# A change to a kernel

A Trainium2 kernel in raw Bass. Each change is traced through the code before it is run; then its result is given, and at the end why.

## The inputs

From the reference program:

~~~python
D_MODEL = 1024
BATCH = 1
SEQ = 512
DEPTH = 1
CHUNK = 64
D_MIX = D_MODEL
D_LRU = D_MIX // 2
LRU_BLOCKS = 8
LRU_BLOCK = D_LRU // LRU_BLOCKS
CONV_WIDTH = 4
LRU_C = 8.0
GLA_HEADS = 4
GLA_DV = (D_MIX - D_LRU) // GLA_HEADS
GLA_DK = GLA_DV // 2
GLA_K = GLA_HEADS * GLA_DK
GLA_V = GLA_HEADS * GLA_DV
GATE_RANK = 16
GATE_TAU = 16.0
D_FF = ((8 * D_MODEL // 3 + 255) // 256) * 256
EPS = 1e-6
SPLIT_SIZES = (D_LRU, D_LRU, GLA_K, GLA_K, GLA_V, GLA_V, GATE_RANK)
P_IN = sum(SPLIT_SIZES)
SPLIT_IDX = tuple(int(v) for v in np.cumsum(SPLIT_SIZES)[:-1])
DEPTH_2 = 2
N_A_LAYERS = DEPTH_2 // 2
N_B_LAYERS = DEPTH_2 - N_A_LAYERS
RMS_EPS = 1e-6
RET_HEADS = 4
RET_QK_DIM = D_MODEL // RET_HEADS
RET_V_DIM = 2 * D_MODEL // RET_HEADS
RET_CHUNK = 128
RET_IN = 2 * RET_HEADS * RET_QK_DIM + 2 * RET_HEADS * RET_V_DIM
FFN_HIDDEN = ((8 * D_MODEL + 3 * 256 - 1) // (3 * 256)) * 256
NSA_HEADS = 16
NSA_GROUPS = 4
NSA_REP = NSA_HEADS // NSA_GROUPS
NSA_HEAD_DIM = 64
def setup_inputs(seed=0):
    out = dict(first_inputs(seed))
    for name, value in second_inputs(seed + 1).items():
        if name != "x":
            out[name + "_2"] = value
    return out
def setup_inputs(seed=0):
    import zlib
    import numpy as np
    out = dict(_drawn_inputs(seed))
    spreads = {}
    factors = {'lru_ba': 8.0, 'lru_bi': 8.0}
    for name, (base, spread) in spreads.items():
        noise = np.random.default_rng([zlib.crc32(name.encode()), seed]).standard_normal(out[name].shape)
        drawn = base * np.exp(spread * noise) if base else spread * noise
        out[name] = __import__('jax').numpy.asarray(drawn.astype(out[name].dtype))
    for name, factor in factors.items():
        out[name] = (out[name] * factor).astype(out[name].dtype)
    return out
~~~

## The kernel

This version passes the check below. Parts that the changes do not touch are left out, as marked.

~~~python
from contextlib import ExitStack
import math
import concourse.bass as bass
import numpy as np
from concourse import mybir
F32 = mybir.dt.float32
F32R = mybir.dt.float32r
ACT = mybir.ActivationFunctionType
ALU = mybir.AluOpType
AX_X = mybir.AxisListType.X
S = 512
EPS = 1e-6
# ... lines 13 to 33 left out
class Plan:
    def __init__(self):
        self.units, self.first, self.bank, self._turn = [], {}, {}, 0
    def turn(self):
# ... lines 38 to 40 left out
    def tile(self, name, m, bank=None):
        kt = K_TILES[name]
        self.first[name, m] = len(self.units)
        self.bank[name, m] = self.turn() if bank is None else bank
        for k in range(0, kt, 8):
            self.units.append((name, m, k * 128, min(8, kt - k) * 128))
    def tokens(self, name, c):
        self.first[name, c] = len(self.units)
        for tt in range(4):
            self.bank[name, c, tt] = self.turn()
# ... lines 51 to 55 left out
def plan():
# ... lines 57 to 70 left out
    for h in range(4):
# ... lines 72 to 74 left out
        for j in range(4):
            p.bank["scores", h, j] = p.turn()
        for m in range(4, 8):
            p.tile("ret_t", 8 * h + m)
    for m in range(8):
        p.tile("ret_out", m)
    ffn(2)
# ... lines 82 to 90 stand in the diff
    ffn(3)
    return p
class Signal:
    def __init__(self, sem):
# ... lines 95 to 97 left out
    def did(self, *keys):
        self.count += 1
        for key in keys:
            self.value[key] = self.count
        return self.sem
    def at(self, key):
        return self.sem, self.value[key] if self.known else 1
# ... lines 105 to 107 left out
def build(nc, D, out):
    p = plan()
    n_units = len(p.units)
    with ExitStack() as ctx:
        def sem(name):
            return ctx.enter_context(nc.semaphore(name))
        def sb(name, shape, dt=F32, stack=ctx):
            return stack.enter_context(nc.sbuf_tensor(name, shape, dt))
        XT = sb("XT", [128, 8, S])
        AH = sb("AH", [128, 8, S], F32R)
        AL = sb("AL", [128, 8, S], F32R)
# ... lines 119 to 124 left out
        ACC = sb("ACC", [128, S])
        SQ = [sb(f"SQ{i}", [128, S]) for i in range(2)]
        T = [sb(f"T{i}", [128, S]) for i in range(4)]
        vec = sb("vec", [128, NVEC])
        small = sb("small", [128, 64])
# ... lines 130 to 132 left out
        sums = sb("sums", [128, 4])
        sb("origin", [128, 96])
        BANK = [ctx.enter_context(nc.psum_tensor(f"bank{i}", [128, 512], F32)) for i in range(8)]
# ... lines 136 to 174 left out
        with ExitStack() as ar:
            TT = [sb(f"TT{i}", [128, 4, S], stack=ar) for i in range(2)]
            KHH = sb("KHH", [128, 8, S], F32R, ar)
            KLL = sb("KLL", [128, 8, S], F32R, ar)
            VS = sb("VS", [128, 4, 512], stack=ar)
            GT = sb("GT", [128, 4, 48], stack=ar)
            KCH = sb("KCH", [128, 4, 32], F32R, ar)
            KCL = sb("KCL", [128, 4, 32], F32R, ar)
            VC = sb("VC", [128, 4, 64], stack=ar)
            with ExitStack() as ac:
                CK = sb("CK", [128, 4, S], stack=ac)
                X2 = sb("X2", [128, 16, 124], stack=ac)
                W1 = sb("W1", [128, 16, 256], stack=ac)
# ... lines 188 to 195 stand in the diff
            CM = sb("CM", [128, 3, 8], stack=ar)
        NSS, NPT = len(SS), len(PT)
        CS8, CD8 = T[0][:, 0:256], T[0][:, 256:512]
        PC = [T[1][:, 256 * i:256 * i + 256] for i in range(2)]
# ... lines 200 to 210 left out
        s_tt = [sem(f"s_tt{i}") for i in range(2)]
# ... lines 212 to 217 left out
        free_a, lru_a, gla_a, gate_a, hid_a, ret_a, kv_a, exped, turned = (
            signal(n) for n in ("free_a", "lru_a", "gla_a", "gate_a", "hid_a", "ret_a", "kv_a", "exped", "turned"))
        w_low, x_low, added, inverse, stream = (signal(n) for n in ("w_low", "x_low", "added", "inverse", "stream"))
        free_v, lru_v, gla_v, gate_v, hid_v, ret_v, kv_v, scaled, weighed, set_v = (
            signal(n) for n in ("free_v", "lru_v", "gla_v", "gate_v", "hid_v", "ret_v", "kv_v", "scaled", "weighed",
                                "set_v"))
        zeroed = signal("zeroed")
        def freed(key):
            by = [s for s in (free_a, free_v, scaled, stream, gla_v, x_low) if key in s.value]
            return (by or [free_v])[0].at(key)
        score_bank = {}
# ... lines 229 to 234 left out
        ab, ee, sden, ss, s2, pol, mx = (small[:, 4 * i:4 * i + 4] for i in range(7))
        cneg, cpos = small[:, 28:32], small[:, 32:36]
        eps = small[:, 63:64]
        gain2, once, twice, both = small[:, 36:44], small[:, 44:48], small[:, 48:52], small[:, 52:56]
        ZT, msk = T[0], T[3]
        SUM2, SQ2 = T[0], (T[2], T[1])
        ROWS = [slice(tt * 128, (tt + 1) * 128) for tt in range(4)]
        ORDER = (0, 3, 1, 2)
        TURN_BANKS = (2, 3, 6)
# ... lines 244 to 253 stand in the diff
            for f in range(3):
                e.dma_start(XT[:, f, :], D["xT"][:, f * S:(f + 1) * S]).then_inc(s_x[f], 16)
                weights(e, f)
# ... lines 257 to 270 left out
        def pool_program(e):
            e.memset(bd[:, :, :], 0.0).then_inc(zeroed.did("bd"))
            e.wait_ge(*zeroed.at("bd"))
            for i, name in enumerate(("lru_wa", "lru_wi")):
                for half in range(2):
                    rows = slice(64 * half, 64 * half + 64)
                    e.dma_start(bd[rows, 4 * i:4 * i + 4, rows],
# ... lines 278 to 297 left out
            for g in range(2):
                e.wait_ge(*free_v.at(("att", GROUP * g + GROUP - 1)))
                bias_table(e, g + 2)
        def bias_table(e, g):
            src = bass.AP(D["scratch"].tensor, 4 * g * 640, [[1, 128], [640, 4], [1, 512]])
            e.dma_start(TT[g % 2][:, :, :], src).then_inc(s_tt[g % 2], 16)
        def tensor_program(e):
            tenant = {}
            def enter(b, key):
                if tenant.get(b) is not None:
                    e.wait_ge(*freed(tenant[b]))
                tenant[b] = key
            def part(name, m, kk, x, ready=None, passes=(0, 1, 2)):
                kt, k, u = K_TILES[name], kk % 8, p.first[name, m] + kk // 8
                b, w, sl = p.bank[name, m], u % W_SLOTS, slice(k * 128, (k + 1) * 128)
                for n in passes:
                    if n == 0:
                        if kk == 0:
                            enter(b, (name, m))
                        if k == 0:
                            e.wait_ge(*w_high.at(u))
                        if ready:
                            e.wait_ge(*ready[0](kk))
                    elif n == 1 and ready:
                        e.wait_ge(*ready[1](kk))
                    elif n == 2 and k == 0:
                        e.wait_ge(*w_low.at(u))
                    wt, xx = (WH[w], x[0]) if n == 0 else (WH[w], x[1]) if n == 1 else (WL[w], x[0])
                    t = e.matmul(BANK[b][:, :], wt[:, sl], xx[:, slot(kk) if name == "nsa_out" else kk, :],
                                 start=kk == 0 and n == 0,
                                 stop=kk == kt - 1 and n == 2)
                    if n == 2 and kk == kt - 1:
                        t.then_inc(matmul.did(("unit", u), (name, m)))
                    elif n == 2 and k == 7:
                        t.then_inc(matmul.did(("unit", u)))
            def tile(name, m, x, ready=None):
                for kk in range(K_TILES[name]):
                    part(name, m, kk, x, ready)
# ... lines 336 to 351 left out
            def tokens(name, c, x):
                key = (name, c)
                for q in range(4):
                    u = p.first[key] + q
                    w = u % W_SLOTS
                    for tt in range(4):
# ... lines 358 to 360 left out
                        for k in range(2):
                            kk, sl = 2 * q + k, slice(k * 512, (k + 1) * 512)
# ... lines 363 to 374 left out
            def pair_sums(st, f):
# ... lines 376 to 378 left out
                if q == 0:
                    enter(4, ("sums", st))
                    e.wait_ge(*set_v.at("ones"))
# ... lines 382 to 424 left out
            A = (AH, AL)
# ... lines 426 to 461 left out
            def gla_update():
                for pr in range(2):
                    e.wait_ge(*free_a.at(("kt", pr)))
                    for c in range(8):
                        tt, row = c // 2, 64 * (c % 2)
                        b = 4 + 2 * pr + c % 2
                        if pr == 0 and c % 2 == 0:
                            e.wait_ge(*free_a.at(("w_in_v", 0, tt)))
# ... lines 470 to 478 left out
            def gla_out(pr):
                e.wait_ge(*gla_v.at(("state", pr, 7)))
                e.wait_ge(*free_v.at(("w_in_t", 8 + pr)))
                for hh in range(2):
# ... lines 483 to 486 left out
                    t.then_inc(matmul.did(("o", 2 * pr + hh)))
            def gla_sums(pr):
                if pr == 0:
                    enter(4, "gla")
                for h in (2 * pr, 2 * pr + 1):
                    e.wait_ge(*free_a.at(("o", h)))
# ... lines 493 to 540 left out
            for h in range(4):
# ... lines 542 to 574 left out
                for j in range(4):
                    e.wait_ge(*free_v.at(("scores", h, j)))
                    e.wait_ge(*free_a.at(("ret_v", h, j)))
# ... lines 578 to 603 left out
            def hidden(i):
                for ht in range(2):
                    enter(4 + ht, ("hidden", i, ht))
                    if ht == 0:
                        e.wait_ge(s_w1, 16 * (i + 1))
                        e.wait_ge(*kv_v.at(("x2", i)))
# ... lines 610 to 613 left out
            def compressed(i):
                b = 6 + i
                enter(b, ("cmp", i))
                if i == 0:
                    e.wait_ge(s_w2, 16)
                e.wait_ge(*free_a.at(("hidden", i, 1)))
# ... lines 620 to 627 left out
                t.then_inc(matmul.did(("cmp", i)))
# ... lines 629 to 631 left out
            tile("nsa_t", 8, A, q_split)
            hidden(1)
            compressed(1)
            tile("nsa_t", 0, A)
            enter(6, "gates")
            e.wait_ge(*kv_a.at("sigmoid"))
# ... lines 638 to 644 stand in the diff
                used[what] += 1
                score_bank[key] = b
                enter(b, key)
                return BANK[b]
            def small_scores(f):
                g = f // 2
                b = next_bank("score", (0, 1), ("small", f))
# ... lines 652 to 659 stand in the diff
                        e.matmul(out_at, q, KCH[:, g, :], start=True, stop=False)
                        t = e.matmul(out_at, q, KCL[:, g, :], start=False, stop=True)
                t.then_inc(matmul.did(("small", f)))
            def scores(s):
                f, i, hh, br = STEPS[s]
# ... lines 665 to 670 stand in the diff
                e.matmul(b[:, 0:keys], q, KHH[:, 4 * br + g, 0:keys], start=True, stop=False)
                e.matmul(b[:, 0:keys], q, KLL[:, 4 * br + g, 0:keys], start=False, stop=True).then_inc(
                    matmul.did(("att", s)))
            def small_turn(f):
                b = next_bank("turn", TURN_BANKS, ("small turn", f))
                e.wait_ge(*weighed.at(("small", f)))
                for hh in range(2):
                    t = e.transpose(b[:, 128 * hh:128 * hh + 128], CD8[:, 128 * hh:128 * hh + 128], ident[:, :])
                t.then_inc(matmul.did(("small turn", f)))
            def turn(s):
                b = next_bank("turn", TURN_BANKS, ("turn", s))
                e.wait_ge(*weighed.at(s))
# ... lines 683 to 727 stand in the diff
            for m in range(4, 8):
                tile("nsa_out", m, K)
            row_sums("nsa_out")
            spread("nsa_out", rstok)
# ... lines 732 to 734 left out
        def scalar_program(e):
            prepared = [0]
            def ahead(u):
                while prepared[0] <= min(u, n_units - 1):
# ... lines 739 to 744 left out
                    e.activation(WH[v % W_SLOTS][:, 0:n], RAW[v % RAW_SLOTS][:, 0:n], ACT.Copy).then_inc(w_high.did(v))
            def before(name, m):
                ahead(p.first[name, m] + LOOK)
# ... lines 748 to 750 left out
            def high(st, f, gain):
                e.activation(AH[:, f, :], XT[:, f, :], ACT.Copy, scale=V(gain, f)).then_inc(x_high.did((st, f)))
            def square_for_pair(st, f):
# ... lines 754 to 758 left out
                e.activation(SQ[f % 2][:, :], XT[:, f, :], ACT.Square).then_inc(squared.did((st, f)))
            def square_for_sum(st, f, src, *more):
                if f > 2:
                    e.wait_ge(*added.at((st, f - 2)))
                e.activation(SQ[f % 2][:, :] if f else ACC[:, :], src, ACT.Square).then_inc(
                    squared.did((st, f)), *more)
            def root(st, src, n, count, after):
                e.wait_ge(*after)
                e.activation(rtok[:, 0:n], src[:, 0:n], ACT.Sqrt, bias=eps, scale=1.0 / count).then_inc(
                    rooted.did(st))
            def from_bank4(st, n=4, count=1024):
                e.wait_ge(*matmul.at(("sums", st)))
                e.activation(rtok[:, 0:n], BANK[4][:, 0:n], ACT.Sqrt, bias=eps, scale=1.0 / count).then_inc(
                    free_a.did(("sums", st)))
            def fourth(name, m, st, squares):
# ... lines 774 to 777 left out
                else:
                    e.wait_ge(*free_v.at(("sums", st)))
                    e.activation(rtok[:, 0:4], sums[:, 0:4], ACT.Sqrt, bias=eps, scale=1.0 / 1024).then_inc(
# ... lines 781 to 792 left out
            e.wait_ge(*set_v.at("eps"))
# ... lines 794 to 796 left out
            e.activation(ee, ab, ACT.Exp, scale=-1.0).then_inc(lru_a.did("ee"))
# ... lines 798 to 807 left out
            def lru_decay(f):
                y, r, g, a, tt = LB[f % 2]
                e.wait_ge(*free_a.at(("lru_a", f)))
                if f == 0:
                    e.wait_ge(*lru_v.at("cneg"))
                e.activation(a[:, :], r[:, :], ACT.Exp, scale=cneg[:, f:f + 1]).then_inc(lru_a.did(("a", f)))
                e.activation(tt[:, :], r[:, :], ACT.Tanh, scale=cpos[:, f:f + 1]).then_inc(lru_a.did(("t", f)))
# ... lines 815 to 821 left out
            for f in range(2):
# ... lines 823 to 825 left out
                e.wait_ge(*free_a.at(("zf", f)))
                e.activation(EG[:, f, :], BC[:, f, :], ACT.Abs).then_inc(gla_a.did(("abs", f)))
                e.wait_ge(*gla_a.at(("abs", f)))
                e.activation(EG[:, f, :], EG[:, f, :], ACT.Exp, scale=-1.0).then_inc(gla_a.did(("exp", f)))
# ... lines 830 to 835 left out
            for f in range(2):
                e.wait_ge(*gla_v.at(("bc", f)))
                e.activation(DG[:, f, :], BC[:, f, :].rearrange("p (c t) -> p c t", t=64)[:, :, 63], ACT.Exp,
                             scale=1.0 / 16).then_inc(gla_a.did(("decay", f)))
                e.wait_ge(*gla_v.at(("df", f)))
                e.activation(EG[:, f, :], EG[:, f, :], ACT.Exp, scale=1.0 / 16).then_inc(gla_a.did(("kexp", f)))
# ... lines 842 to 845 left out
            for f in range(2):
                e.wait_ge(*matmul.at(("kt", f)))
                e.activation(KT[:, :, f * 128:(f + 1) * 128], BANK[6 + f][:, :].rearrange("p (a b) -> p a b", b=128),
                             ACT.Copy).then_inc(free_a.did(("kt", f)))
            before_tokens("w_in_v", 0)
            lru_gates(2)
            for tt in range(4):
# ... lines 853 to 855 left out
                e.activation(VG[:, tt, :], BANK[p.bank["w_in_v", 0, tt]][:, :], ACT.Copy,
                             scale=rstok[:, tt:tt + 1]).then_inc(free_a.did(("w_in_v", 0, tt)))
# ... lines 858 to 861 left out
            def gla_take(pr):
                for h in (2 * pr, 2 * pr + 1):
# ... lines 864 to 868 left out
                    e.activation(OG[h], BANK[6 + h % 2][:, :], ACT.Copy, scale=V("gla_norm")).then_inc(
                        gla_a.did(("og", h)))
                    e.activation(SQ[h % 2][:, :], BANK[6 + h % 2][:, :], ACT.Square).then_inc(free_a.did(("o", h)))
# ... lines 872 to 875 left out
            def lru_high(f):
                e.wait_ge(*gate_v.at(("lru", f)))
                e.activation(MH[:, 4 + f, :], XP[f % 2][:, 0:S], ACT.Copy).then_inc(hid_a.did(("m", 4 + f)))
            def head_high(h):
                e.wait_ge(*gate_v.at(("gla", h)))
                e.activation(MH[:, h, :], T[h][:, :], ACT.Copy).then_inc(hid_a.did(("m", h)))
# ... lines 882 to 897 left out
            e.activation(rtok[:, 0:16], BANK[4][:, 0:16], ACT.Sqrt, bias=eps, scale=1.0 / 128).then_inc(
# ... lines 899 to 936 left out
            def hidden_high(n, j):
                e.wait_ge(*gate_v.at((n, j)))
                e.activation(HH[n][:, j, :], T[2 * (j % 2)][:, :], ACT.Copy).then_inc(hid_a.did((n, j)))
            def branch_out(name, st, key, f):
# ... lines 941 to 944 left out
                e.activation(SQ[f % 2][:, :] if f else ACC[:, :], BANK[b][:, :], ACT.Square).then_inc(
                    squared.did((st, f)))
                e.activation(M[key][:, f, :], BANK[b][:, :], ACT.Copy).then_inc(free_a.did((name, f)))
# ... lines 948 to 960 left out
            e.wait_ge(*set_v.at("gain2"))
            for f in range(8):
                three_units("ffn1_out", f)
                e.wait_ge(*free_v.at(("ffn1_out", f)))
                e.activation(AH[:, f, :], XT[:, f, :], ACT.Copy, scale=gain2[:, f:f + 1]).then_inc(
# ... lines 966 to 969 left out
                e.activation(SQ2[f % 2][:, :] if f else SUM2[:, :], XT[:, f, :], ACT.Square,
                             scale=V("final_norm", f)).then_inc(squared.did(("gained", f)))
            opening_ahead("ret_t")
            e.wait_ge(*matmul.at(("sums", "end1")))
            e.activation(rtok[:, 0:4], BANK[4][:, 0:4], ACT.Sqrt, bias=eps, scale=1.0 / 1024).then_inc(
                rooted.did("end1"))
            e.wait_ge(*inverse.at("twice"))
            e.activation(rtok[:, 4:8], twice, ACT.Sqrt, bias=eps, scale=1.0 / 1024).then_inc(rooted.did("ret"))
            for h in range(4):
# ... lines 979 to 981 left out
                for tt in range(4):
# ... lines 983 to 985 left out
                    e.activation(VR[:, tt, :], BANK[p.bank["ret_v", h, tt]][:, :], ACT.Copy,
                                 scale=rstok[:, tt:tt + 1]).then_inc(free_a.did(("ret_v", h, tt)))
                before("ret_t", 8 * h + 4)
                for et in range(4):
# ... lines 990 to 992 left out
                    e.activation(OR[:, et, :], BANK[4 + et][:, :], ACT.Copy).then_inc(free_a.did(("or", h, et)))
                ret_silu(e, h, 0)
                before("ret_t", 8 * h + 5)
                for et in range(4):
                    e.wait_ge(*free_a.at(("or", h, et)))
# ... lines 998 to 1004 left out
                for et in range(4):
                    k = 4 * h + et
                    e.wait_ge(*gate_v.at(("ret", k)))
                    e.activation(RH[:, k, :], T[et][:, :], ACT.Copy).then_inc(hid_a.did(("r", k)))
# ... lines 1009 to 1022 left out
            def halves(own_key, t, half, own, other, *waits):
                rows, rest = slice(64 * half, 64 * half + 64), slice(64 - 64 * half, 128 - 64 * half)
                if other is None:
                    e.activation(own[rows], t[rows], ACT.Copy).then_inc(kv_a.did(own_key))
                    return
                e.activation(own[rows], t[rows], ACT.Copy).then_inc(kv_a.did((own_key, "own")))
                e.activation(other[rest], t[rows], ACT.Copy).then_inc(kv_a.did(own_key))
# ... lines 1030 to 1035 left out
            before_tokens("kv_v", 0)
            for tt in range(4):
                e.wait_ge(*matmul.at(("kv_v", 0, tt)))
                e.activation(VS[:, tt, :], BANK[p.bank["kv_v", 0, tt]][:, :], ACT.Copy,
                             scale=rstok[:, tt:tt + 1]).then_inc(free_a.did(("kv_v", 0, tt)))
            for f in range(8):
                high("q", f, "mix_pre1")
            def hidden_act(i):
                for ht in range(2):
                    e.wait_ge(*matmul.at(("hidden", i, ht)))
                    if i == 1 and ht == 0:
                        e.wait_ge(*matmul.at(("cmp", 0)))
                    e.activation(HC[:, ht, :], BANK[4 + ht][:, 0:124], ACT.Silu).then_inc(
                        free_a.did(("hidden", i, ht)))
            hidden_act(0)
            e.wait_ge(*matmul.at(("cmp", 0)))
            e.wait_ge(*set_v.at("kc"))
            e.activation(KCH[:, :, 0:31], BANK[6][:, 0:128].rearrange("p (g n) -> p g n", g=4)[:, :, 0:31],
                         ACT.Copy).then_inc(kv_a.did("kc"))
            before("nsa_t", 8)
            e.wait_ge(*free_v.at(("nsa_t", 8)))
            e.activation(T[3][0:48, :], T[3][0:48, :], ACT.Sigmoid).then_inc(kv_a.did("sigmoid"))
            hidden_act(1)
            def query_high(n):
                g = n // 2
                e.wait_ge(*free_v.at(("nsa_t", n)))
                if g > 1:
                    e.wait_ge(*matmul.at(("att", GROUP * (g - 1) - 1)))
                for half in range(2):
                    halves(("q", 2 * n + half), T[2 + n % 2], half, QHL[g % 2][:, 2 * (n % 2) + half, :], None)
            before("nsa_t", 0)
# ... lines 1067 to 1086 stand in the diff
                    _, i, hh, br = STEPS[s]
                    u, scores = s // 4, SS[s % NSS][:, 0:128 * (i + 1)]
                    e.wait_ge(*free_v.at(("att", s)))
                    if s % 4 == 0 and u >= 4:
# ... lines 1091 to 1106 stand in the diff
            before("nsa_out", 0)
            ahead(p.first["nsa_out", 2] + LOOK + 1)
            for f in range(8):
# ... lines 1110 to 1123 left out
        def vector_program(e):
# ... lines 1125 to 1132 left out
            def before(name, m):
                ahead(p.first[name, m] + LOOK)
# ... lines 1135 to 1146 left out
            def add_pair(st, q):
                e.wait_ge(*squared.at((st, 2 * q + 1)))
                e.tensor_tensor(SQ[1][:, :], SQ[1][:, :], SQ[0][:, :], ALU.add).then_inc(added.did((st, q)))
            def add_square(st, f):
# ... lines 1151 to 1153 left out
                e.tensor_tensor(ACC[:, :], ACC[:, :], SQ[f % 2][:, :], ALU.add).then_inc(added.did((st, f)))
# ... lines 1155 to 1176 left out
            e.memset(ones[:, :], 1.0).then_inc(set_v.did("ones"))
            e.memset(eps, EPS).then_inc(set_v.did("eps"))
            e.wait_ge(s_const, 32)
            e.tensor_tensor(gain2, V("final_norm", 0, 8), V("mix_pre0", 0, 8), ALU.mult).then_inc(set_v.did("gain2"))
            for i in range(2):
                e.memset(XP[i][:, 0:3], 0.0).then_inc(set_v.did(("xp", i)))
# ... lines 1183 to 1193 left out
            e.memset(msk[:, :], 1.0).then_inc(set_v.did("msk1"))
            e.wait_ge(*set_v.at("msk1"))
            e.memset(msk[:, 0:S:64], 0.0).then_inc(set_v.did("msk"))
            def lru_evac(f):
                if f < 2:
                    e.wait_ge(*set_v.at(("xp", f)))
# ... lines 1200 to 1212 left out
            def lru_decay(f):
                y, r, g, a, tt = LB[f % 2]
                e.wait_ge(*free_a.at(("lru_i", f)))
# ... lines 1216 to 1275 left out
            for f in range(2):
# ... lines 1277 to 1282 left out
                if f == 0:
                    e.wait_ge(*set_v.at("msk"))
# ... lines 1285 to 1419 left out
            def post_norm(st, key, post, to):
                def scale(f):
# ... lines 1422 to 1447 left out
            e.tensor_tensor(twice, BANK[4][:, 4:8], once, ALU.mult).then_inc(free_v.did(("sums", "end1")))
# ... lines 1449 to 1477 left out
            for h in range(4):
# ... lines 1479 to 1510 left out
                invert(("head", h), rso, 4, free_a.at(("sums", ("head", h))))
# ... lines 1512 to 1534 left out
            invert("ret_out", rstok, 4, free_a.at(("sums", "ret_out")))
            stream_in("f2", *post_norm("ret_out", "ret", "mix_post0", "f2"), "ffn_pre0")
            ffn_in(2, "f2", False)
            branch_sums("ffn2_out", "end2")
            opening_ahead("kv_t")
            invert("end2", rstok, 4, free_a.at(("sums", "end2")))
            stream_in("kv", *post_norm("end2", 2, "ffn_post0", "kv"), "kv_norm")
            fourth("kv_t", 3, "kv", False)
            for k in (KCH, KCL):
                e.memset(k[:, :, :].bitcast(F32), 0.0).then_inc(set_v.did("kc"))
            e.memset(VC[:, :, :], 0.0).then_inc(set_v.did("vc"))
            def kv_tile(n):
                if n < 4:
                    if n == 0:
                        e.wait_ge(*free_v.at("kv"))
                    scaled_out(CK[:, n, :], "kv_t", n)
                    return
                t = T[n % 4]
                before("kv_t", n)
                scaled_out(t[:, :], "kv_t", n)
                for half in range(2):
                    k = 4 * (n // 2 - 2) + 2 * (n % 2) + half
                    own, rest = slice(64 * half, 64 * half + 64), slice(64 - 64 * half, 128 - 64 * half)
                    e.wait_ge(*kv_a.at((("k", k), "own")))
                    e.wait_ge(*free_v.at(("kv_t", n)))
                    e.tensor_tensor(KLL[own, k, :], t[own], KHH[own, k, :], ALU.subtract)
                    e.tensor_tensor(KLL[rest, k, :], t[own], KHH[own, k, :], ALU.subtract).then_inc(
                        kv_v.did(("k", k)))
            def windows(i):
                for g in range(4):
                    e.wait_ge(*free_v.at(("kv_t", 2 * i + g // 2)))
                    for par in range(2):
# ... lines 1567 to 1570 left out
                        e.tensor_copy(X2[64 * par:64 * par + 64, :, 31 * g:31 * g + 31], win).then_inc(
                            kv_v.did(("pairs", i)))
                pe = V("pe_k" if i == 0 else "pe_v", 0, 16).rearrange("p (l o) -> p l o", o=1)
                e.wait_ge(*kv_v.at(("pairs", i)))
                e.tensor_tensor(X2[:, :, :], X2[:, :, :], pe.broadcast_to([128, 16, 124]), ALU.add).then_inc(
                    kv_v.did(("x2", i)))
# ... lines 1577 to 1581 left out
            before_tokens("kv_v", 0)
# ... lines 1583 to 1585 left out
            e.wait_ge(*kv_a.at("kc"))
            e.tensor_tensor(KCL[:, :, 0:31], BANK[6][:, 0:128].rearrange("p (g n) -> p g n", g=4)[:, :, 0:31],
                            KCH[:, :, 0:31], ALU.subtract).then_inc(free_v.did(("cmp", 0)))
            before("nsa_t", 8)
            e.wait_ge(*matmul.at(("nsa_t", 8)))
            e.wait_ge(*kv_a.at(("k", 7)))
            e.tensor_tensor(T[3][0:48, :], BANK[p.bank["nsa_t", 8]][0:48, :], RS[0:48, :], ALU.mult).then_inc(
                free_v.did(("nsa_t", 8)))
            e.wait_ge(*matmul.at(("cmp", 1)))
            e.wait_ge(*set_v.at("vc"))
            for i in range(4):
                e.tensor_copy(VC[32 * i:32 * i + 31, :, :],
                              BANK[7][0:31, 0:256].rearrange("p (g d) -> p g d", g=4)).then_inc(free_v.did(("cmp", 1)))
            def query(n):
                g, t = n // 2, T[2 + n % 2]
                e.wait_ge(*matmul.at(("nsa_t", n)))
                e.scalar_tensor_tensor(t[:, :], BANK[p.bank["nsa_t", n]][:, :], 0.125, RS[:, :], ALU.mult,
                                       ALU.mult).then_inc(free_v.did(("nsa_t", n)))
                for half in range(2):
                    own, rest = slice(64 * half, 64 * half + 64), slice(64 - 64 * half, 128 - 64 * half)
                    q = QHL[g % 2][:, 2 * (n % 2) + half, :]
                    e.wait_ge(*kv_a.at(("q", 2 * n + half)))
                    e.wait_ge(*free_v.at(("nsa_t", n)))
                    e.tensor_tensor(q[rest], t[own], q[own], ALU.subtract).then_inc(kv_v.did(("q", 2 * n + half)))
            before("nsa_t", 0)
            query(0)
            e.wait_ge(*matmul.at("gates"))
            e.tensor_copy(GT[:, :, :], BANK[6][:, 0:192].rearrange("p (a b) -> p a b", a=4)).then_inc(
                free_v.did("gates"))
# ... lines 1615 to 1625 stand in the diff
            top, total, weight = (CM[:, n, :].rearrange("p (a b) -> p a b", a=2) for n in range(3))
            def over_keys(t):
                return bass.AP(t.tensor, t.offset, [*t.ap, [0, 32]])
            def gates_of(f, i, br, n, step):
                g = GT[:, i, 6 * f + br:6 * f + br + 1]
                return bass.AP(g.tensor, g.offset, [g.ap[0], [3, 2], [step, n]])
# ... lines 1632 to 1639 stand in the diff
                    e.wait_ge(*weighed.at(("shifted", f - 1)))
                for i in range(4):
                    row, k = TT[g % 2][:, r, :], 7 + 8 * i
                    bias = bass.AP(row.tensor, row.offset + 128 * i + 96, [row.ap[0], [512, 2], [-16, k]])
                    e.tensor_tensor(small[:, :, i, 0:k], b[:, :, i, 0:k], bias, ALU.add).then_inc(
# ... lines 1645 to 1650 stand in the diff
                e.scalar_tensor_tensor(shifted, over_keys(top), GUARD, small, ALU.max, ALU.subtract).then_inc(
                    weighed.did(("shifted", f)))
            def small_weights(f):
                e.wait_ge(*exped.at(("small", f)))
                e.tensor_reduce(total, shifted, AX_X, ALU.add).then_inc(weighed.did(("total", f)))
                e.wait_ge(*weighed.at(("total", f)))
                if f == 0:
                    e.wait_ge(*set_v.at("gates"))
                e.scalar_tensor_tensor(weight, total, TINY, gates_of(f, 0, 0, 4, 48), ALU.max, ALU.mult).then_inc(
# ... lines 1660 to 1665 stand in the diff
                f, i, hh, br = STEPS[s]
# ... lines 1667 to 1672 stand in the diff
                e.tensor_tensor_reduce(SS[s % NSS][:, 0:keys], BANK[score_bank["att", s]][:, 0:keys], bias, -1.0,
                                       -GUARD, ALU.add, ALU.min, NM[:, s % 8:s % 8 + 1]).then_inc(
                    free_v.did(("att", s)))
            def weights_of(u):
                f, i, _, _ = STEPS[4 * u]
                sums4, c = (t[:, u % 4, :].rearrange("p (a b) -> p a b", a=2) for t in (SM, CF))
                e.wait_ge(*exped.at(4 * u + 3))
                if u == 0:
                    e.wait_ge(*set_v.at("gates"))
                if u >= 4:
                    e.wait_ge(*weighed.at(4 * u - 13))
                e.scalar_tensor_tensor(c, sums4, TINY, gates_of(f, i, 1, 2, 1), ALU.max, ALU.mult).then_inc(
                    weighed.did(("over", u)))
                e.wait_ge(*weighed.at(("over", u)))
                e.reciprocal(c, c).then_inc(weighed.did(("weights", u)))
            def weigh(s):
                _, i, hh, br = STEPS[s]
                u, n = s // 4, 2 * hh + br
# ... lines 1691 to 1716 stand in the diff
                if f > 2:
                    before("nsa_out", f)
                if 0 < f < 7:
                    add_square("nsa_out", f)
            opening_ahead("ffn3_in")
            invert("nsa_out", rstok, 4, free_a.at(("sums", "nsa_out")))
# ... lines 1723 to 1725 left out
            invert("end3", rstok, 4, free_a.at(("sums", "end3")))
            scale, update = post_norm("end3", 3, "ffn_post1", "out")
            for f in range(8):
                scale(f)
# ... lines 1730 to 1738 left out
        def _(eng):
            sync_program(eng)
        @block.scalar
        def _(eng):
            scalar_program(eng)
        @block.vector
        def _(eng):
            vector_program(eng)
        @block.tensor
        def _(eng):
            tensor_program(eng)
        @block.gpsimd
        def _(eng):
            pool_program(eng)
def feature_tiles(w, columns=None):
# ... lines 1754 to 1826 left out
    d["kv_v"] = token_tiles(w[:, np.r_[768:1024, 1280:1536]])
    w = a["nsa_w_in_2"][0]
    d["nsa_t"] = feature_tiles(w)
# ... lines 1830 to 1848 left out
~~~

## The check

Each version is built for the chip and then run in the instruction-level simulator with its race detector on. The run must end, and the outputs must be finite and agree with the reference within bounds. A version can fail by a data race, a semaphore race, a deadlock, NaN or inf, wrong values, a read of memory that it has not written, or a refusal by the build. The simulator fills memory that was never written with NaN and refuses most reads of bytes that still belong to an earlier tile. The race detector takes semaphore waits and drains, with what follows from them, as order. Queue order serves between TensorE's matmuls and transposes, except in the row-tile case below; on another engine it does not order a compute instruction's write after an earlier compute instruction's read, whatever the distance. It also counts as data races, when nothing orders them, two engines on one PSUM bank and 32-partition quadrant, reads included; two matmuls from different row tiles of one tiling mode into one bank and quadrant; and two Pool instructions in which different Q7 cores both read or both write the same 16 partitions, the cores being counted from each operand's start partition. A wait on an engine's compute instruction covers its earlier compute instructions. Most reads of SBUF or PSUM bytes last written under another tensor's name are refused, padding included.

## Change 1, to the kernel above

~~~diff
--- before.py
+++ after.py
@@ -82,9 +82,9 @@
     for m in range(8):
         p.tile("kv_t", m)
     p.tokens("kv_v", 0)
-    for m in (8, 0, 1):
+    for m in (8, 0):
         p.tile("nsa_t", m)
-    for m in range(2, 8):
+    for m in range(1, 8):
         p.tile("nsa_t", m, bank=7)
     for m in range(8):
         p.tile("nsa_out", m)
@@ -188,8 +188,8 @@
                 HC = sb("HC", [128, 2, 124], stack=ac)
                 W2 = sb("W2", [128, 2, 2, 128], stack=ac)
             QHL = [sb(f"QHL{i}", [128, 4, S], F32R, ar) for i in range(2)]
-            SS = [sb(f"SS{i}", [128, S], stack=ar) for i in range(6)] + SQ
-            PT = [sb(f"PT{i}", [128, S], stack=ar) for i in range(7)] + [ACC]
+            SS = [sb(f"SS{i}", [128, S], stack=ar) for i in range(8)] + SQ
+            PT = [sb(f"PT{i}", [128, S], stack=ar) for i in range(5)] + [ACC]
             NM = sb("NM", [128, 8], stack=ar)
             SM = sb("SM", [128, 4, 4], stack=ar)
             CF = sb("CF", [128, 4, 4], stack=ar)
@@ -244,10 +244,22 @@
         STEPS = [(f, i, hh, br) for f in range(8) for i in ORDER for br in range(2) for hh in range(2)]
         N = len(STEPS)
         PAIR, GROUP = N // 8, N // 4
-        SCALE, TURN, FIRST, SECOND = 4, 6, 9, 11
-        LAST = N + SECOND
+        SCALE, TURN, VALUES = 6, 9, 14
+        LAST = N + VALUES
         def out_at(f):
-            return max(PAIR * f + PAIR + SECOND - 4, GROUP * (f // 2) + GROUP) + 1
+            return max(PAIR * f + PAIR + VALUES - 4, GROUP * (f // 2) + GROUP) + 1
+        def small_at(f):
+            return PAIR * f - 6 if f else 2
+        def query_after(s):
+            return {4: 1, 15: 2}.get(s, s // PAIR + 1 if 2 * PAIR <= s <= 6 * PAIR and s % PAIR == 0 else None)
+        def queries_before(s):
+            return {4: 2}.get(s, s // PAIR + 2 if PAIR <= s < 6 * PAIR and s % PAIR == 0 else None)
+        def queries_in(s):
+            if s < 4:
+                return 1, s + 4
+            if 6 <= s < 14:
+                return 2, s - 6
+            return (s // PAIR + 2, s % PAIR // 2) if PAIR <= s < 6 * PAIR and s % 2 else None
         def slot(f):
             return 4 * (f % 2) + f // 2
         def sync_program(e):
@@ -638,7 +650,8 @@
             for tt in range(4):
                 t = e.transpose(BANK[6][:, 48 * tt:48 * tt + 48], T[3][0:48, ROWS[tt]], ident[0:48, 0:48])
             t.then_inc(matmul.did("gates"))
-            tile("nsa_t", 1, A)
+            for kk in range(4):
+                part("nsa_t", 1, kk, A)
             used = {"score": 0, "turn": 0}
             def next_bank(what, banks, key):
                 b = banks[used[what] % len(banks)]
@@ -652,8 +665,9 @@
                 if f == 0:
                     e.wait_ge(*free_v.at(("cmp", 0)))
                 for hh in range(2):
-                    e.wait_ge(*kv_a.at(("q", 2 * f + hh)))
-                    e.wait_ge(*kv_v.at(("q", 2 * f + hh)))
+                    if f > 0:
+                        e.wait_ge(*kv_a.at(("q", 2 * f + hh)))
+                        e.wait_ge(*kv_v.at(("q", 2 * f + hh)))
                     for i in range(4):
                         q = QHL[g % 2][:, 2 * (f % 2) + hh, i * 128:(i + 1) * 128]
                         out_at = b[:, 128 * hh + 32 * i:128 * hh + 32 * i + 32]
@@ -665,6 +679,9 @@
                 g, keys = f // 2, 128 * (i + 1)
                 q = QHL[g % 2][:, 2 * (f % 2) + hh, i * 128:(i + 1) * 128]
                 b = next_bank("score", (0, 1), ("att", s))
+                if s < 2:
+                    e.wait_ge(*kv_a.at(("q", s)))
+                    e.wait_ge(*kv_v.at(("q", s)))
                 if s % GROUP < 4:
                     e.wait_ge(*kv_a.at(("k", 4 * br + g)))
                     e.wait_ge(*kv_v.at(("k", 4 * br + g)))
@@ -683,45 +700,46 @@
                 for j in range(STEPS[s][1] + 1):
                     t = e.transpose(b[:, ROWS[j]], SS[s % NSS][:, ROWS[j]], ident[:, :])
                 t.then_inc(matmul.did(("turn", s)))
-            def values(u, br):
+            def small_values(f):
+                enter(4 + f % 2, ("pair", f))
+                if f == 0:
+                    e.wait_ge(*free_v.at(("cmp", 1)))
+                e.wait_ge(*free_a.at(("small turn", f)))
+                for i in range(4):
+                    rows = slice(32 * i, 32 * i + 32)
+                    for hh in range(2):
+                        t = e.matmul(BANK[4 + f % 2][64 * hh:64 * hh + 64, ROWS[i]], VC[rows, f // 2, :],
+                                     PC[f % 2][rows, 128 * hh:128 * hh + 128], start=True, stop=False)
+                t.then_inc(matmul.did(("small values", f)))
+            def values(u):
                 f, i, _, _ = STEPS[4 * u]
-                c = 64 * (f // 2) + 256 * br
-                if br == 0 and i == ORDER[0]:
-                    enter(4 + f % 2, ("pair", f))
                 if u == 0:
                     e.wait_ge(*free_a.at(("kv_v", 0, 3)))
-                e.wait_ge(*free_a.at(("turn", 4 * u + 2 * br + 1)))
-                for j in range(i + 1):
-                    for hh in range(2):
-                        t = e.matmul(BANK[4 + f % 2][64 * hh:64 * hh + 64, ROWS[i]], VS[:, j, c:c + 64],
-                                     PT[(4 * u + 2 * br + hh) % NPT][:, ROWS[j]], start=br == 0 and j == 0, stop=False)
-                t.then_inc(matmul.did(("values", u, br)))
-            def small_values(u):
-                f, i, _, _ = STEPS[4 * u]
-                if u == 0:
-                    e.wait_ge(*free_v.at(("cmp", 1)))
-                e.wait_ge(*free_a.at(("small turn", f)))
-                rows = slice(32 * i, 32 * i + 32)
-                for hh in range(2):
-                    t = e.matmul(BANK[4 + f % 2][64 * hh:64 * hh + 64, ROWS[i]], VC[rows, f // 2, :],
-                                 PC[f % 2][rows, 128 * hh:128 * hh + 128], start=False, stop=True)
-                t.then_inc(matmul.did(("mix", u)))
+                e.wait_ge(*free_a.at(("turn", 4 * u + 3)))
+                for br in range(2):
+                    c = 64 * (f // 2) + 256 * br
+                    for j in range(i + 1):
+                        for hh in range(2):
+                            t = e.matmul(BANK[4 + f % 2][64 * hh:64 * hh + 64, ROWS[i]], VS[:, j, c:c + 64],
+                                         PT[(4 * u + 2 * br + hh) % NPT][:, ROWS[j]], start=False,
+                                         stop=br == 1 and j == i)
+                t.then_inc(matmul.did(("values", u)))
             for s in range(LAST):
-                if s < N and s % PAIR == 0:
-                    small_scores(s // PAIR)
                 if TURN <= s < N + TURN:
-                    if (s - TURN) % PAIR == 0:
-                        small_turn((s - TURN) // PAIR)
                     turn(s - TURN)
                 if s < N:
                     scores(s)
-                if s >= FIRST and (s - FIRST) % 4 == 0 and s < N + FIRST:
-                    values((s - FIRST) // 4, 0)
-                if s >= SECOND and (s - SECOND) % 4 == 0:
-                    values((s - SECOND) // 4, 1)
-                    small_values((s - SECOND) // 4)
-                if s < 3 * GROUP and s % 2 == 0:
-                    part("nsa_t", 2 + s // PAIR, s % PAIR // 2, A)
+                for f in range(8):
+                    if s == small_at(f):
+                        small_scores(f)
+                    if s == small_at(f) + 7:
+                        small_turn(f)
+                if s >= VALUES and (s - VALUES) % 4 == 0:
+                    if (s - VALUES) % PAIR == 0:
+                        small_values((s - VALUES) // PAIR)
+                    values((s - VALUES) // 4)
+                if queries_in(s):
+                    part("nsa_t", *queries_in(s), A)
             K = (KHH, KLL)
             three("nsa_out", (0, 1, 2), K, split_of("o"))
             tile_by_pass("nsa_out", 3, K)
@@ -1067,20 +1085,13 @@
             e.wait_ge(*matmul.at(("cmp", 1)))
             query_high(0)
             before("nsa_t", 1)
-            query_high(1)
-            for s in range(LAST + 2):
+            for s in range(LAST + 3):
                 if TURN <= s < N + TURN:
                     v = s - TURN
-                    f, n = v // PAIR, 128 * (STEPS[v][1] + 1)
-                    if v % PAIR == 0:
-                        e.wait_ge(*matmul.at(("small turn", f)))
-                        if f > 1:
-                            e.wait_ge(*matmul.at(("mix", 4 * f - 5)))
-                        e.activation(PC[f % 2], BANK[score_bank["small turn", f]][:, 0:256], ACT.Copy).then_inc(
-                            free_a.did(("small turn", f)))
+                    n = 128 * (STEPS[v][1] + 1)
                     e.wait_ge(*matmul.at(("turn", v)))
                     if v >= NPT:
-                        e.wait_ge(*matmul.at(("values", (v - NPT) // 4, (v - NPT) % 4 // 2)))
+                        e.wait_ge(*matmul.at(("values", (v - NPT) // 4)))
                     e.activation(PT[v % NPT][:, 0:n], BANK[score_bank["turn", v]][:, 0:n], ACT.Copy).then_inc(
                         free_a.did(("turn", v)))
                 if s < N:
@@ -1091,16 +1102,22 @@
                         e.wait_ge(*weighed.at(("over", u - 4)))
                     e.activation(scores, scores, ACT.Exp, bias=NM[:, s % 8:s % 8 + 1], scale=-1.0,
                                  accum_out=SM[:, u % 4, 2 * hh + br:2 * hh + br + 1]).then_inc(exped.did(s))
-                    if s % PAIR == 0:
-                        e.wait_ge(*weighed.at(("shifted", s // PAIR)))
-                        e.activation(CD8, CD8, ACT.Exp, scale=-1.0).then_inc(exped.did(("small", s // PAIR)))
-                    if s < 3 * GROUP and s % PAIR == 0:
-                        before("nsa_t", 2 + s // PAIR)
-                    if s < 3 * GROUP and s % PAIR == PAIR - 1:
-                        query_high(2 + s // PAIR)
+                if query_after(s):
+                    query_high(query_after(s))
+                if queries_before(s):
+                    before("nsa_t", queries_before(s))
                 for f in range(8):
+                    if s == small_at(f) + 2:
+                        e.wait_ge(*weighed.at(("shifted", f)))
+                        e.activation(CD8, CD8, ACT.Exp, scale=-1.0).then_inc(exped.did(("small", f)))
+                    if s == small_at(f) + 7:
+                        e.wait_ge(*matmul.at(("small turn", f)))
+                        if f > 1:
+                            e.wait_ge(*matmul.at(("small values", f - 2)))
+                        e.activation(PC[f % 2], BANK[score_bank["small turn", f]][:, 0:256], ACT.Copy).then_inc(
+                            free_a.did(("small turn", f)))
                     if s == out_at(f):
-                        e.wait_ge(*matmul.at(("mix", 4 * f + 3)))
+                        e.wait_ge(*matmul.at(("values", 4 * f + 3)))
                         e.wait_ge(*matmul.at(("att", GROUP * (f // 2) + GROUP - 1)))
                         e.activation(KHH[:, slot(f), :], BANK[4 + f % 2][:, :], ACT.Copy).then_inc(
                             x_high.did(("o", f)))
@@ -1615,11 +1632,8 @@
             e.wait_ge(*free_v.at("gates"))
             e.reciprocal(GT[:, :, :], GT[:, :, :]).then_inc(set_v.did("gates"))
             before("nsa_t", 1)
-            query(1)
             e.wait_ge(*kv_v.at(("k", 3)))
             e.memset(CS8, NEG).then_inc(set_v.did("small"))
-            def bias_wait(f):
-                e.wait_ge(s_tt[f // 2 % 2], 16 * (f // 4 + 1))
             def by_head(t):
                 return t.rearrange("p (a b k) -> p a b k", a=2, b=4)
             small, shifted = by_head(CS8), by_head(CD8)
@@ -1632,8 +1646,7 @@
             def small_scores(f):
                 g, r = f // 2, 2 * (f % 2)
                 b = BANK[score_bank["small", f]][:, 0:256].rearrange("p (a b k) -> p a b k", a=2, b=4)
-                if f % 2 == 0:
-                    bias_wait(f)
+                e.wait_ge(s_tt[g % 2], 16 * (g // 2 + 1))
                 e.wait_ge(*matmul.at(("small", f)))
                 e.wait_ge(*set_v.at("small"))
                 if f > 0:
@@ -1645,6 +1658,7 @@
                         free_v.did(("small", f)))
                 e.wait_ge(*free_v.at(("small", f)))
                 e.tensor_reduce(top, small, AX_X, ALU.max).then_inc(weighed.did(("top", f)))
+            def small_shifted(f):
                 e.wait_ge(*weighed.at(("top", f)))
                 if f > 0:
                     e.wait_ge(*matmul.at(("small turn", f - 1)))
@@ -1660,6 +1674,7 @@
                     weighed.did(("small over", f)))
                 e.wait_ge(*weighed.at(("small over", f)))
                 e.reciprocal(weight, weight).then_inc(weighed.did(("small weight", f)))
+            def small_weighed(f):
                 e.wait_ge(*weighed.at(("small weight", f)))
                 e.tensor_tensor(shifted, shifted, over_keys(weight), ALU.mult).then_inc(weighed.did(("small", f)))
             def biased_scores(s):
@@ -1667,6 +1682,8 @@
                 g, keys = f // 2, 128 * (i + 1)
                 row = TT[g % 2][:, 2 * (f % 2) + hh, :]
                 bias = bass.AP(row.tensor, row.offset + 128 * i + 127, [row.ap[0], [-1, keys]])
+                if s == 0:
+                    e.wait_ge(s_tt[0], 16)
                 e.wait_ge(*matmul.at(("att", s)))
                 if s >= NSS:
                     e.wait_ge(*matmul.at(("turn", s - NSS)))
@@ -1691,26 +1708,30 @@
                 weighted = SS[s % NSS][:, 0:128 * (i + 1)]
                 e.wait_ge(*weighed.at(("weights", u)))
                 e.tensor_scalar(weighted, weighted, CF[:, u % 4, n:n + 1], None, ALU.mult).then_inc(weighed.did(s))
-            for s in range(LAST + 2):
-                if s < N and s % PAIR == 0:
-                    small_scores(s // PAIR)
+            for s in range(LAST + 3):
                 if s < N:
                     biased_scores(s)
-                if s % 4 == 0 and SCALE <= s < N + SCALE:
-                    weights_of((s - SCALE) // 4)
                 if SCALE <= s < N + SCALE:
+                    if s % 4 == SCALE % 4:
+                        weights_of((s - SCALE) // 4)
                     weigh(s - SCALE)
-                if s < N and s % PAIR == 2:
-                    small_weights(s // PAIR)
-                if s < 3 * GROUP and s % PAIR == 0:
-                    before("nsa_t", 2 + s // PAIR)
-                if s < 3 * GROUP and s % PAIR == PAIR - 1:
-                    query(2 + s // PAIR)
                 for f in range(8):
-                    if s == out_at(f):
+                    if s == small_at(f):
+                        small_scores(f)
+                    if s == small_at(f) + 1:
+                        small_shifted(f)
+                    if s == small_at(f) + 4:
+                        small_weights(f)
+                    if s == small_at(f) + 5:
+                        small_weighed(f)
+                    if s == out_at(f) + 1:
                         e.wait_ge(*x_high.at(("o", f)))
                         e.tensor_tensor(KLL[:, slot(f), :], BANK[4 + f % 2][:, :], KHH[:, slot(f), :],
                                         ALU.subtract).then_inc(x_low.did(("o", f), ("pair", f)))
+                if query_after(s):
+                    query(query_after(s))
+                if queries_before(s):
+                    before("nsa_t", queries_before(s))
             before("nsa_out", 0)
             ahead(p.first["nsa_out", 2] + LOOK + 1)
             for f in range(8):
~~~

### Trace

1. Hunks in order.
- Plan: `nsa_t` 1 moves to bank 7; later `turn()` results shift by one.
- SS becomes 8 tiles + SQ, PT 5 tiles + ACC, so NSS=10 and NPT=6.
- SCALE/TURN/VALUES = 6/9/14, with new helpers `small_at`, `query_after`, `queries_before`, `queries_in`.
- Tensor: half of `nsa_t` 1 before the loop; q waits move into `scores`; `small_values(f)` now opens banks 4/5 for all four i; `values(u)` merges both branches with `start=False`; the loop is reordered.
- Scalar: PC, CD8, PT and out copies are re-timed; key "mix" becomes "values" and "small values".
- Vector: `bias_wait` is replaced; small work is split in four; `query` is re-timed; KLL is one trip later.

2. Constants. N = 8·4·2·2 = 128, PAIR=16, GROUP=32, LAST=142. SS+PT was 6+7=13 tiles and is 8+5=13 now, so space is unchanged.

3. Bank 7 for `nsa_t` 1. Is the old tenant gone? `part("nsa_t", 1, 0, A)` calls `enter(7, ...)`, whose tenant is ("cmp", 1). `freed` finds it in free_v at the last of the four VC copies, and the vector program issues those before `query(0)`. Tile 2 enters at s=6 and waits for `query(1)`, which vector issues in trip 4. Parts 4..7 of tile 1 run at s=0..3, tile 2 at s=6..13, tile 3 at odd s=17..31, tile 7 at 81..95. All eight kk are covered. The body of `turn()` is left out, but `enter` waits on whatever tenant a bank has.

4. PT with six slots. Turn v=6 at scalar trip 15 reuses slot 0 and waits `values((6-6)//4)` = values(0), issued at tensor trip 14. v=10 at trip 19 waits values(1), from trip 18. v=127 waits values(30), from trip 134. values(u) at 14+4u needs the copy of turn 4u+3, from trip 12+4u. No cycle appears, and every reader is covered.

5. SS with ten slots. `biased_scores(10)` waits turn(0), issued at tensor trip 9. NM has eight slots: the write at s=10 needs exp(2) done; `weights_of(0)` in trip 6 waited exped 3. At s=14, `weights_of(1)` in trip 10 waited exped 7, against the needed 6. Closed. CF: u=4 waits weighed(3), from trip 9, and itself runs at 22.

6. Bias tables. `e.wait_ge(s_tt[0], 16)` precedes step 0. TT[1] is first read by small_scores(2) at s=26, which waits s_tt[1]≥16, so att 32 is behind it. f=4 at s=58 waits s_tt[0]≥32, and Pool's reload waited att 31. The last small read of group g is at 32g+10, before att 32g+31.

7. Query waits. small_scores(0) drops its q waits, but scores(0) and scores(1) made them for keys 0 and 1 in earlier trips of the same queue, and small_scores(0) is at s=2. small_scores(1) at s=10 uses query 1, from trip 4. Query 4, at trip 48, overwrites QHL[0] after `matmul.at(("att", 31))`. These close.

8. Pair banks. small_values(2) at s=46 enters bank 4, whose tenant ("pair", 0) is released by KLL at vector trip 34. f=4 at 78 needs trip 66. The last out copy is at scalar trip 139 and vector trip 140, inside LAST+3 = 145.

9. Small values, the new accumulation opening. The lines are:
`rows = slice(32 * i, 32 * i + 32)`
`t = e.matmul(BANK[4 + f % 2][64 * hh:64 * hh + 64, ROWS[i]], VC[rows, f // 2, :], PC[f % 2][rows, ...], start=True, stop=False)`
Run for f=0, s=14: i=0, hh=0 contracts partitions 0..31, which is row tile 0, into bank 4 partitions 0..63, columns 0..127. i=0, hh=1 goes to partitions 64..127. Next i=1, hh=0 contracts partitions 32..63, row tile 1, into bank 4 partitions 0..63, columns 128..255. The shape is the same (K=32, M=64), so the tiling mode is the same, and quadrants 0 and 1 of bank 4 are the same.

10. Is anything between those two? The only waits in `small_values` stand before the i loop: `enter`, `("cmp", 1)` and `("small turn", f)`. Inside the loop there is no wait, and only the final matmul increments. Queue order is not enough here: the Trainium skill's PSUM page says different row tiles may not access one bank at once and software must synchronise them, and that such writes into one bank × quadrant raise the collision. The disjoint columns do not help, since the conflict is per bank and quadrant. The check names this pair as a data race. i=2 and i=3 repeat it, for each of the eight f.

11. Did the removed arrangement have order here? Old `small_values(u)` issued one i only, at trip 4u+11. The next came four trips later, behind `free_a.at(("turn", 4u+7))`. That copy waited on a tensor turn issued at trip 4u+13, after the first small matmul, and a wait covers the engine's earlier instructions. So the old row tiles were ordered by a semaphore chain; the new loop has lost it.

12. Second question on the same lines: the written bits. Each `start=True` clears the whole 2 KiB bank on its quadrants. After i=0 sets columns 0..127, i=1's start clears them; after i=3 only columns 384..511 hold set bits. values(0) then writes i=0 with `start=False` on clear bits and overwrites, so the small-branch term is lost for i=0, 1 and 2. Only i=3 keeps it. On a chip the sums would be wrong.

13. Remaining places. CD8: `small_shifted(f)` waits small turn f-1 and scalar exps at small_at+2 after "shifted". PC[f%2] waits small values f-2, long issued. Score banks alternate through `used`; att 3 takes bank 0 after att 2 is freed. `small_weighed` at +5 comes before small turn at +7. No fault.

14. Weighing. Two faults follow from the new `small_values`: unordered writes from different row tiles into one bank and quadrant, and starts that clear earlier slices' bits. Both are present on every schedule. The row-tile conflict is met during the run at the first `small_values(0)`, between i=0 and i=1. The forecast is a data race on PSUM bank 4.

Verdict before the run: it fails with a data race (chance of passing: 3 in 100).

### Result

The version failed with a data race.

~~~text
PsumBankConflict: PSUM bank conflict (core 0): PE WRITE(bank4) and the earlier PE WRITE(bank4) both use PSUM bank 4, partitions 0-31, and nothing orders them: the earlier instruction is PE instruction #6325 and engine PE is only synchronized with PE instructions through #6306. PSUM collision: two Tensor Engine matmuls from different row tiles (stationary operands at SBUF partitions 0 and 32, tiling mode 32x64) write the same PSUM bank quadrant (partitions 0-63 and 0-63) without ordering. The PE array runs different row tiles of one tiling mode concurrently; on trn2 this is NRT error 1004 (PSUM_COLLISION) at 4 or more fp32 columns per matmul and silently wrong sums at 1-2 columns.
Prior Instruction I-14660 :  PE Matmult wait:S[free_a]>=86 out=[dt.float32@bank4_set:[[512, 64], [1, 128]]] in=[dt.float32@T1_set:[[512, 32], [1, 128]], dt.float32@VC_set:[[256, 32], [1, 64]]] start_tensor_calc=True stop_tensor_calc=False tile_size=(32, 64) tile_position=(0, 0) 
Current Instruction I-14662 :  PE Matmult out=[dt.float32@bank4_set+128:[[512, 64], [1, 128]]] in=[dt.float32@T1_set+16384:[[512, 32], [1, 128]], dt.float32@VC_set+8192:[[256, 32], [1, 64]]] start_tensor_calc=True stop_tensor_calc=False tile_size=(32, 64) tile_position=(32, 0) 
~~~

## Trying a fix

Steps 9 and 10 found this. #6325 is the matmul at `tile_position=(32, 0)`, i=1, hh=0, and I-14660 is the i=0 one; PE is synchronized only through #6306. The repair tried here orders the four slices and also keeps each start from clearing earlier slices' bits.

~~~diff
--- before.py
+++ after.py
@@ -708,8 +708,10 @@
                 for i in range(4):
                     rows = slice(32 * i, 32 * i + 32)
+                    if i > 0:
+                        e.wait_ge(*matmul.at(("small slice", f, i - 1)))
                     for hh in range(2):
                         t = e.matmul(BANK[4 + f % 2][64 * hh:64 * hh + 64, ROWS[i]], VC[rows, f // 2, :],
-                                     PC[f % 2][rows, 128 * hh:128 * hh + 128], start=True, stop=False)
-                t.then_inc(matmul.did(("small values", f)))
+                                     PC[f % 2][rows, 128 * hh:128 * hh + 128], start=i == 0, stop=False)
+                    t.then_inc(matmul.did(("small slice", f, i), ("small values", f)))
             def values(u):
                 f, i, _, _ = STEPS[4 * u]
~~~

Each slice now waits for the hh=1 matmul of the slice before it, which covers hh=0 too. Only i=0 starts, once per quadrant pair, so later slices overwrite clear columns and `values` adds to set bits. The key `("small values", f)` ends at slice 3. The 24 added increments come from earlier matmuls, so no cycle appears and no space is used. The remaining risk is a fault elsewhere in the re-timed loop, hidden until now. Chance of passing: 88 in 100.

The patched version stopped with an error in the simulator.

~~~text
RuntimeError: I-14720: start=False matmul into bank4 outside an open accumulation group in that PSUM bank (none started, already stopped, or the data belongs to another group): missing start=True?
~~~

### A second try, on top of the first

The first try was right in its cause but fell short: the row-tile conflict is gone and the slices now form one accumulation group, whose stop was left as before. I-14720 writes bank4 with start=False and finds no open group. Since `small_values(0)` now starts only at i=0, all four `values` calls of a pair belong to that group, for each bank half. Yet `stop=br == 1 and j == i` ends it in every call. At s=14 `values(0)`, with i=0, stops both halves; at s=18 `values(1)`, with i=3, comes with start=False. I-14720 is likely its first matmul, some fifty instructions past the slices near I-14660. The repair must keep the group open until the last call, i = `ORDER[-1]` = 2, and stop it there in each half. A new start in `values` would clear the bits that carry the small branch.

~~~diff
--- before.py
+++ after.py
@@ -725,5 +725,5 @@
                             t = e.matmul(BANK[4 + f % 2][64 * hh:64 * hh + 64, ROWS[i]], VS[:, j, c:c + 64],
                                          PT[(4 * u + 2 * br + hh) % NPT][:, ROWS[j]], start=False,
-                                         stop=br == 1 and j == i)
+                                         stop=i == ORDER[-1] and br == 1 and j == i)
                 t.then_inc(matmul.did(("values", u)))
             for s in range(LAST):
~~~

Each half of bank 4 or 5 now has one start, at slice 0, and one stop, in `values(4f+3)` with i=2, br=1, j=2. ScalarE's output copy waits on that key and VectorE's read waits on that copy, so both come after the stop. The written bits stay set over all 512 columns, so the sums are right. The risk is that the group is tracked by columns and objects to earlier slices lacking their own stop, or that another fault of the re-timed loop shows. Chance of passing: 84 in 100.

The patched version passed the check.

The run confirms the two patches together; the patched version was not run on a chip. The waits cure the row-tile conflict. They give up the overlap of the four slices and keep the batched opening. No run tested `start=i == 0` alone. The first try misread one number: in the race message #6325 is the earlier instruction, the i=0 matmul I-14660 at `tile_position=(0, 0)`, and the i=1 matmul at `tile_position=(32, 0)` is I-14662. No other printed place needs mending.

## Why change 1 failed

The rule that decides the race stands in the message and in the Trainium skill's PSUM page: different row tiles of one tiling mode may not write one bank and quadrant at once, and software must order them. Before the change, one slice was issued per call, and a copy awaited between calls reached back past the earlier small matmul. A chip would be harmed: the collision is measured on trn2 with error 1004 at four or more fp32 columns, and here there are 128.

The first try's run showed a further fault. By the same rule the change already carried it, though the race stopped its run first. In the simulator these `start=False` matmuls need an open accumulation group in their bank, and a stop on their half of it closes it. Before the change, each `values(u, 0)` began its slice with a start and `small_values(u)` stopped it. The change moved the starts out to `small_values(f)` but let each of four `values(u)` calls stop. By the PSUM page the stop has no observable effect on hardware, so this one is a fault of the program's flags that the simulator refuses.

The trace in hindsight. The forecast was right. Steps 9 and 10 decided it, naming the bank, the two row tiles and the missing wait. Step 11's account of the lost order recounts correctly: turn 4u+7 is issued at old trip 4u+13, after the small matmul at 4u+11. Step 3 rested partly on the left-out `turn()` body and said so.

Step 12's second fault, later starts clearing the bits of slices 0 to 2 before `values` adds to them, was never run on its own, because the race stopped the first run. The PSUM page supports it, and the patched version lacks it: only slice 0 starts.

The trace missed a third fault on the same lines. Step 1 notes that `values(u)` merges both branches with `start=False`, but no step follows its stop into the next call. The first try kept that stop, and its run ended on it.

To carry over. When matmuls on 32-row slices are gathered into one loop, check whether different row tiles now write the same PSUM bank and quadrant with no semaphore between them, and whether each `start=True` clears the bits of a slice that is still to be added to. When a start moves to cover several calls, move the stop to the last of them.
